# A change to a kernel

A Trainium2 kernel in raw Bass. Each change is traced through the code before it is run; then its result is given, and at the end why.

## The inputs

From the reference program:

~~~python
D_MODEL = 1024
BATCH = 1
SEQ = 256
DEPTH = 2
N_EVEN = (DEPTH + 1) // 2
N_ODD = DEPTH // 2
EPS = 1e-6
GM_GROUPS = 4
GM_CH = D_MODEL // 8
GM_WIDTH = GM_GROUPS * GM_CH
GM_CHUNK = 128
POOL_WINDOWS = (2, 4, 8, 16)
POOL_GROUPS = len(POOL_WINDOWS)
POOL_CH = D_MODEL // 8
POOL_WIDTH = POOL_GROUPS * POOL_CH
POOL_MAXW = max(POOL_WINDOWS)
EVEN_IN = 2 * GM_WIDTH + POOL_WIDTH
EVEN_MIX = GM_WIDTH + POOL_WIDTH
DA_HEADS = D_MODEL // 128
DA_QK_DIM = 64
DA_V_DIM = 2 * DA_QK_DIM
DA_Q_WIDTH = DA_HEADS * 2 * DA_QK_DIM
DA_V_WIDTH = DA_HEADS * DA_V_DIM
ODD_IN = 2 * DA_Q_WIDTH + DA_V_WIDTH
Q_BLOCK = 128
ROPE_THETA = 10000.0
PEER_HEADS = 8
PEER_NKEYS = 128
PEER_EXPERTS = PEER_NKEYS * PEER_NKEYS
PEER_QDIM = 256
PEER_HALF = PEER_QDIM // 2
PEER_TOPK = 16
PEER_TOKEN_BLOCK = 128
DEPTH_2 = 1
N_MEM = 256
D_MIX = D_MODEL
HEAD_DIM = 64
RET_WIDTH = D_MIX // 2
RWKV_WIDTH = D_MIX - RET_WIDTH
RET_HEADS = RET_WIDTH // HEAD_DIM
RWKV_HEADS = RWKV_WIDTH // HEAD_DIM
def setup_inputs(seed=0):
    out = dict(first_inputs(seed))
    for name, value in second_inputs(seed + 1).items():
        if name != "x":
            out[name + "_2"] = value
    return out
def setup_inputs(seed=0):
    import zlib
    import numpy as np
    out = dict(_drawn_inputs(seed))
    spreads = {}
    factors = {'norm_mix': 3.981,
     'norm_ffn': 3.41,
     'ev_g_v': 8.0,
     'ev_b_s': 7.454,
     'ev_pool_scale': 6.049,
     'od_lam_q1': 8.0,
     'od_g_sub': 7.06,
     'ret_gn_w_2': 2.876,
     'ret_gn_b_2': 7.042,
     'rwkv_w_up_2': 8.0,
     'rwkv_a0_2': 3.865,
     'rwkv_a_up_2': 3.745,
     'rwkv_k_k_2': 3.352,
     'rwkv_k_a_2': 2.755,
     'rwkv_gn_w_2': 3.26,
     'rwkv_gn_b_2': 7.379,
     'norm_xattn_2': 8.0,
     'norm_mem_2': 7.089,
     'norm_mlp_2': 5.928}
    for name, (base, spread) in spreads.items():
        noise = np.random.default_rng([zlib.crc32(name.encode()), seed]).standard_normal(out[name].shape)
        drawn = base * np.exp(spread * noise) if base else spread * noise
        out[name] = __import__('jax').numpy.asarray(drawn.astype(out[name].dtype))
    for name, factor in factors.items():
        out[name] = (out[name] * factor).astype(out[name].dtype)
    return out
~~~

## The kernel

This version passes the check below. Parts that the changes do not touch are left out, as marked.

~~~python
import math
import numpy as np
import concourse.bass as bass
from concourse import mybir
F32 = mybir.dt.float32
F32R = mybir.dt.float32r
I32 = mybir.dt.int32
U32 = mybir.dt.uint32
ALU = mybir.AluOpType
ACT = mybir.ActivationFunctionType
AX_X = mybir.AxisListType.X
P = 128
D = 1024
KB = D // P
T = 256
TT = T // P
BANK = 512
RING = 4
HEADS, TOPK, KEYS = 8, 16, 128
CHUNK = 64
# ... lines 21 to 27 left out
def shape_constants():
# ... lines 29 to 40 left out
    parts = [
        ("ident", eye), ("ones", np.ones((P, P))), ("half_ones", same_half), ("rot", rot),
        ("iota", np.tile(p, (P, 1))), ("iota16", np.tile(np.arange(16), (P, 1))),
# ... lines 44 to 48 left out
    at = 0
# ... lines 50 to 73 left out
    before = (s < t) & chunk_same
# ... lines 75 to 85 left out
        self.sem = nc.alloc_semaphore(name)
        self.base = 0
    def at(self, n):
        return n + self.base
    def close(self, raised):
        self.base += raised
# ... lines 92 to 100 left out
        self.tiles, self.count, self.first = tiles, count, first
def view(t, at, n, w):
    return t[:, at:at + n * w].rearrange("p (n w) -> p n w", w=w)
# ... lines 104 to 106 left out
        self.at = sb("pick_at", [P, TT, 2, TOPK], U32)
# ... lines 108 to 118 left out
class Core:
    def __init__(self, nc, dram):
        self.nc, self.dram = nc, dram
        sb = lambda name, shape, dt=F32: nc.alloc_sbuf_tensor(name, shape, dt)
        aligned = lambda: (nc.sbuf_base + 31) // 32 * 32
        def over(name, shape, dt, start):
            return nc.alloc_sbuf_tensor_at(name, shape, dt, offset=start)
        arena_at = aligned()
        self.arena = sb("arena", [P, P * T])
# ... lines 128 to 130 left out
        self.h_low = sb("h_low", [P, KB, T], F32R)
        self.scratch = over("scratch", [P, 2 * KB * T], F32, h_at)
        self.act_high = over("act_high", [P, RING, T], F32R, h_at)
        self.act_low = over("act_low", [P, RING, T], F32R, h_at + RING * T * 4)
        self.hidden_high = over("hidden_high", [P, 32, T], F32R, arena_at + 4 * 10240)
        self.hidden_low = over("hidden_low", [P, 32, T], F32R, arena_at + 4 * 18432)
# ... lines 137 to 146 stand in the diff
        self.gain = sb("gain", [P, 4, KB])
        self.trig = sb("trig", [P, 4, T])
        self.pick = Picks(sb)
        self.bank = [nc.alloc_psum_tensor(f"bank{i}", [P, BANK], F32) for i in range(8)]
        self.flags = {}
        self.segments = []
        self.next_segment = 0
    def sig(self, name):
        if name not in self.flags:
            self.flags[name] = Signal(self.nc, name)
        return self.flags[name]
    def c(self, name):
        a, b = CONST[name]
        return self.const[:, a:b]
    def col(self, name, n=None):
        a, b = COLS[name]
        return self.cols[:, a:b] if n is None else self.cols[:, a + n:a + n + 1]
    def add_segment(self, name):
        tiles = self.dram[name]
        first = self.segments[-1].first + self.segments[-1].count if self.segments else 0
        self.segments.append(Segment(tiles, tiles.shape[0], first))
    def load_tile(self, sp, seg, n, slot):
        sp.wait_ge(self.sig("tiles_used").sem, n + (seg.first + 1))
        sp.dma_start(self.raw[:, slot, :], seg.tiles[n]).then_inc(self.sig(f"slot{slot}_loaded").sem, 16)
# ... lines 171 to 174 left out
    def stream(self, sp, seg, k):
# ... lines 176 to 180 left out
    def take_segment(self):
        k = self.next_segment
        self.next_segment += 1
        return self.segments[k], k
    def make_high(self, act, seg, n, slot):
        act.wait_ge(self.sig(f"slot{slot}_loaded").sem, n * (16 // RING) + 16 * (seg.first // RING + 1))
        self.nc.scalar.activation(self.high[:, slot, :], self.raw[:, slot, :], ACT.Identity) \
            .then_inc(self.sig("high_ready").sem, 1)
    def make_low(self, eng, seg, n, slot):
        eng.wait_ge(self.sig("high_ready").sem, n + (seg.first + slot + 1))
        eng.tensor_tensor(self.low[:, slot, :], self.raw[:, slot, :], self.high[:, slot, :].bitcast(F32), ALU.subtract) \
            .then_inc(self.sig(f"low{slot}_ready").sem, 1)
    def wait_turn(self, pe, seg, turn, slot):
        pe.wait_ge(self.sig(f"low{slot}_ready").sem, turn + (seg.first // RING + 1))
    def paced(self, eng, seg, per_turn, ahead, make, finish, every=1):
        turns = seg.count // per_turn
        for n in range(ahead):
            make(0, n)
        def turn(i, last):
# ... lines 200 to 208 left out
    def norm(self, src, gain, shift, scaled, dst=None):
        nc, sig = self.nc, self.sig
        squared, summed, rooted, step = (sig(n) for n in ("squared", "square_sums", "rooted", "dve_step"))
# ... lines 212 to 214 left out
        with nc.Block() as block:
# ... lines 216 to 237 left out
            def _(pe):
# ... lines 239 to 241 left out
                    mm = nc.tensor.matmul(sums, self.c("ones"), scaled[:, k, :], start=(k == 0), stop=(k == KB - 1))
                mm.then_inc(summed.sem, 1)
# ... lines 244 to 262 left out
    def split(self, src, high, low):
        nc, rounded = self.nc, self.sig("norm_rounded")
        pairs = src.shape[1] // 2
        with nc.Block() as block:
            @block.scalar
            def _(act):
                for n in range(pairs):
                    nc.scalar.activation(high[:, 2 * n:2 * n + 2, :], src[:, 2 * n:2 * n + 2, :], ACT.Identity).then_inc(rounded.sem, 1)
# ... lines 271 to 277 left out
    def product(self, out, slot, rhs, k, start, stop):
        high, low = self.high[:, slot, k * P:(k + 1) * P], self.low[:, slot, k * P:(k + 1) * P]
        skip = not (start or stop)
        mm = None
# ... lines 282 to 284 left out
    def linear(self, engine, take, groups=1, rhs=None):
        nc, sig = self.nc, self.sig
        free, used = sig("bank_free"), sig("tiles_used")
        rhs_high, rhs_low = rhs or (self.h_high, self.h_low)
        seg, k = self.take_segment()
        blocks = seg.count // groups
        per_turn = RING * groups
        with nc.Block() as block:
            @block.sync
            def _(sp):
                self.stream(sp, seg, k)
            @block.tensor
            def _(pe):
                with pe.Fori(0, blocks // RING) as turn:
                    for b in range(RING):
                        pe.wait_ge(free.sem, turn * RING + free.at(b + 1 - RING))
                        for g in range(groups):
                            slot = (b * groups + g) % RING
                            pe.wait_ge(sig(f"low{slot}_ready").sem,
# ... lines 304 to 308 left out
            def take_out(eng):
                def finish(i, t):
                    b = t // groups
                    eng.wait_ge(used.sem, i * per_turn + (seg.first + RING + t + 1))
                    take(i * RING + b, self.bank[b][:, 0:T]).then_inc(free.sem, 1)
                return finish
            def make_high(act):
                return lambda i, t: self.make_high(act, seg, i * per_turn + (t - t % RING), t % RING)
            def make_low(eng, slots):
                def make(i, t):
                    if t % RING in slots:
                        self.make_low(eng, seg, i * per_turn + (t - t % RING), t % RING)
                return make
            nothing = lambda i, t: None
            @block.scalar
            def _(act):
                self.paced(act, seg, per_turn, RING - 1, make_high(act), take_out(act) if engine == "scalar" else nothing, groups)
            @block.vector
            def _(dve):
                self.paced(dve, seg, per_turn, RING - 1, make_low(dve, (0, 2)), take_out(dve) if engine == "vector" else nothing, groups)
            @block.gpsimd
            def _(pool):
                self.paced(pool, seg, per_turn, RING - 1, make_low(pool, (1, 3)), nothing)
# ... lines 332 to 334 left out
    def add_to_x(self, gate=None):
# ... lines 336 to 341 left out
    def load(self, eng, pairs):
        loaded = self.sig("small_loaded")
        for dst, name in pairs:
            eng.dma_start(dst, self.dram[name]).then_inc(loaded.sem, 16)
        eng.wait_ge(loaded.sem, loaded.at(16 * len(pairs)))
        return 16 * len(pairs)
def setup(core):
    nc, sig = core.nc, core.sig
    loaded, step, sined = sig("small_loaded"), sig("dve_step"), sig("angles_ready")
    pos = core.scratch[:, 0:2 * T].bitcast(I32)
    pos_f = view(core.scratch, 2 * T, 2, T)
    turns = core.scratch[:, 4 * T:5 * T]
    angle = view(core.scratch, 5 * T, 4, T)
    n = [0]
    with nc.Block() as block:
        @block.sync
        def _(sp):
            core.first_tiles(sp, 0)
        @block.scalar
        def _(act):
            n[0] = core.load(act, [(core.const[:], "resident"), (core.cols[:], "cols"), (pos, "positions")] +
                             [(core.x[:], "x")])
            nc.scalar.activation(core.gain[:, 0, :], core.col("c"), ACT.Silu)
            act.wait_ge(sined.sem, sined.at(1))
            nc.scalar.activation(core.trig[:], angle, ACT.Sin)
        @block.vector
# ... lines 368 to 375 stand in the diff
            link(nc.vector.tensor_copy(pos_f, pos.rearrange("p (n t) -> p n t", n=2)))
            for which, freq in enumerate(("inv_freq_a", "inv_freq_b")):
                for quarter in range(2):
                    out = angle[:, 2 * which + quarter, :]
                    link(nc.vector.tensor_scalar(out, pos_f[:, which, :], core.c(freq), None, ALU.mult))
                    link(nc.vector.tensor_scalar(turns, out, 1.0 / (2 * math.pi), 0.25 * quarter, ALU.mult, ALU.add))
                    link(nc.vector.tensor_scalar(turns, turns, ROUND, None, ALU.add))
                    link(nc.vector.tensor_scalar(turns, turns, ROUND, None, ALU.subtract))
                    high = 6.28125
                    mid = float(np.float32(np.round((2 * math.pi - high) * 2 ** 20) / 2 ** 20))
                    low = 2 * math.pi - high - mid
# ... lines 387 to 389 left out
                    if quarter:
                        link(nc.vector.tensor_scalar(out, out, math.pi / 2, None, ALU.add))
                    link(nc.vector.tensor_scalar(out, out, 3.1415925, -3.1415925, ALU.min, ALU.max))
            nc.vector.memset(core.scratch[:, 11 * T:11 * T + 1], 0.0).then_inc(sined.sem, 1)
            step.used = link.n
    step.close(step.used)
# ... lines 396 to 473 stand in the diff
        if n % 4 == 3 or n == len(src) - 1:
            mm.then_inc(raised.sem, 1)
def token_major(core, jobs):
    nc, sig = core.nc, core.sig
    turned, kept = sig("turned"), sig("turned_kept")
    groups = []
    for src, dst in jobs:
        blocks = src.shape[1]
# ... lines 482 to 484 left out
    with nc.Block() as block:
        @block.tensor
        def _(pe):
            for n, (src, dst, t, b) in enumerate(groups):
                if n >= 4:
                    pe.wait_ge(kept.sem, kept.at(n - 3))
                transposes(core, pe, [src[:, b + i, t * P:(t + 1) * P] for i in range(4)], [core.bank[n % 4]], turned)
        @block.scalar
        def _(act):
            for n, (src, dst, t, b) in enumerate(groups):
                act.wait_ge(turned.sem, turned.at(n + 1))
                nc.scalar.activation(dst[:, t, b * P:(b + 4) * P], core.bank[n % 4][:], ACT.Identity).then_inc(kept.sem, 1)
    turned.close(len(groups))
    kept.close(len(groups))
def even_mixer(core):
    nc, sig, A = core.nc, core.sig, core.arena
# ... lines 501 to 505 left out
    spatial, bias = view(A, 8192, 4, P), view(A, 8704, 4, P)
# ... lines 507 to 509 left out
    step, loaded = sig("dve_step"), sig("small_loaded")
# ... lines 511 to 515 left out
    with nc.Block() as block:
        @block.sync
        def _(sp):
            n[0] = core.load(sp, [(spatial, "ev_w_s"), (bias, "ev_b_s"), (inv_count, "inv_count"),
                                    (w_pool, "ev_w_pool"), (mask, "even_mask")])
# ... lines 521 to 524 left out
                mm = nc.tensor.matmul(mean, core.c("ones"), v[:, g, :], start=(g == 0), stop=(g == 3))
# ... lines 526 to 528 left out
                mm = nc.tensor.matmul(var, core.c("ones"), squares[:, g, :], start=(g == 0), stop=(g == 3))
            mm.then_inc(vars_.sem, 1)
        @block.scalar
        def _(act):
            nc.scalar.activation(v, v, ACT.Gelu).then_inc(gelus.sem, 1)
            nc.scalar.activation(u, u, ACT.Gelu)
            act.wait_ge(vars_.sem, vars_.at(1))
            nc.scalar.activation(root, var, ACT.Sqrt, bias=core.c("eps"), scale=1.0 / 512).then_inc(rooted.sem, 1)
# ... lines 537 to 589 left out
        def _(act):
            for g in range(4):
                act.wait_ge(pools.sem, pools.at(g + 1))
                nc.scalar.activation(cat[:, 4 + g, :], core.bank[4 + g][:, 0:T], ACT.Identity, scale=core.col("ev_pool_scale", g))
# ... lines 594 to 603 left out
    nc, sig, A = core.nc, core.sig, core.arena
    queries, keys = view(A, 0, 16, T), view(A, 4096, 16, KEYS)
    core.linear("scalar", core.copy_to(queries))
    scored, kept, loaded = sig("keys_scored"), sig("key_scores_kept"), sig("small_loaded")
# ... lines 608 to 610 left out
        def _(sp):
            n[0] = core.load(sp, [(A[:, 4096:4096 + 16 * KEYS], f"peer_keys{layer}")])
# ... lines 613 to 625 left out
        def _(act):
            for g in range(TT * 4):
                act.wait_ge(scored.sem, scored.at(g + 1))
                nc.scalar.activation(core.arena[:, SCORES_AT + g * BANK:SCORES_AT + (g + 1) * BANK], core.bank[g % 4][:], ACT.Identity) \
                    .then_inc(kept.sem, 1)
# ... lines 631 to 633 left out
def peer_scores(core, layer):
    nc, sig = core.nc, core.sig
    used, free, step, picked = sig("tiles_used"), sig("bank_free"), sig("dve_step"), sig("experts_picked")
    seg, k = core.take_segment()
    acts = view(core.arena, 0, P, T)
# ... lines 639 to 642 left out
    with nc.Block() as block:
        @block.sync
        def _(sp):
            core.stream(sp, seg, k)
# ... lines 647 to 657 left out
        def _(pool):
            core.paced(pool, seg, RING, RING - 1, lambda i, t: core.make_low(pool, seg, i * RING + (t - t % RING), t % RING),
                       lambda i, t: None)
        @block.scalar
        def _(act):
            def high(i, t):
# ... lines 664 to 680 left out
        def _(dve):
            link = Chain(step, dve)
            for h in range(HEADS):
# ... lines 684 to 720 left out
                iota = core.c("iota16").unsqueeze(1).to_broadcast([P, 16, 16])
# ... lines 722 to 738 left out
def peer_gates(core, layer):
    nc, sig, b = core.nc, core.sig, core.pick
    exped, gated, turned, step = sig("gates_exped"), sig("gates_ready"), sig("turned"), sig("dve_step")
    gates = b.expo[:].rearrange("p t h k -> p (t h) k")
    total = b.total[:]
    with nc.Block() as block:
        @block.scalar
        def _(act):
            nc.scalar.activation(b.expo[:], b.expo[:], ACT.Exp).then_inc(exped.sem, 1)
        @block.vector
        def _(dve):
# ... lines 750 to 756 left out
            for n in range(3):
                dve.wait_ge(turned.sem, turned.at(n + 1))
                nc.vector.tensor_copy(b.by_pick[:, n, :], core.bank[n][:, 0:T])
        @block.tensor
        def _(pe):
            for n in range(3):
# ... lines 763 to 765 left out
                else:
                    src = [b.chosen[:, n, t, :] for t in range(TT)]
                transposes(core, pe, src, [core.bank[n]], turned)
    step.close(step.used)
    turned.close(3)
    exped.close(1)
# ... lines 772 to 812 stand in the diff
    seg, k = core.take_segment()
    acts = view(core.arena, 0, P, T)
    out = [core.bank[4 + d // 2][:, (d % 2) * T:(d % 2 + 1) * T] for d in range(KB)]
    with nc.Block() as block:
        @block.sync
        def _(sp):
            core.stream(sp, seg, k)
        @block.tensor
        def _(pe):
# ... lines 822 to 824 left out
            with pe.Fori(0, P // RING) as turn:
                for slot in range(RING):
                    core.wait_turn(pe, seg, turn, slot)
                    pe.wait_ge(split.sem, turn * RING + split.at(slot + 1))
# ... lines 829 to 835 left out
            mm.then_inc(summed.sem, 1)
        def high(act):
            def make(i, t):
                core.make_high(act, seg, i * RING + (t - t % RING), t % RING)
                nc.scalar.activation(core.act_high[:, t % RING, :], acts[:, i * RING + t, :], ACT.Identity).then_inc(rounded.sem, 1)
            return make
        @block.scalar
        def _(act):
            def pace(i, t):
                act.wait_ge(used.sem, i * RING + (seg.first + RING + t + 1))
            core.paced(act, seg, RING, RING - 1, high(act), pace)
        @block.vector
        def _(dve):
            def make(i, t):
                dve.wait_ge(rounded.sem, i * RING + rounded.at(t + 1))
                slot = t % RING
                nc.vector.tensor_tensor(core.act_low[:, slot, :], acts[:, i * RING + t, :], core.act_high[:, slot, :].bitcast(F32),
                                        ALU.subtract).then_inc(split.sem, 1)
# ... lines 854 to 856 left out
            dve.wait_ge(summed.sem, summed.at(1))
# ... lines 858 to 860 left out
        def _(pool):
            def make(i, t):
                if t % 2:
                    core.make_low(pool, seg, i * RING + (t - t % RING), t % RING)
            core.paced(pool, seg, RING, RING - 1, make, lambda i, t: None)
# ... lines 866 to 875 left out
def rope(core, src, dst, pairs, cos, sin):
    nc, sig = core.nc, core.sig
    swapped, taken, straight = sig("halves_swapped"), sig("halves_taken"), sig("straight_ready")
    step = sig("dve_step")
# ... lines 880 to 882 left out
    with nc.Block() as block:
        @block.tensor
        def _(pe):
            for n in range(pairs):
                if n >= 4:
                    pe.wait_ge(taken.sem, taken.at(n - 3))
# ... lines 889 to 891 left out
        def _(pool):
            for n in range(pairs):
                nc.gpsimd.tensor_tensor(dst[:, 2 * n:2 * n + 2, :], src[:, 2 * n:2 * n + 2, :], cosb, ALU.mult) \
                    .then_inc(straight.sem, 1)
        @block.vector
        def _(dve):
            link = Chain(step, dve)
            for n in range(pairs):
                dve.wait_ge(swapped.sem, swapped.at(n + 1))
                i = nc.vector.tensor_tensor(side[:, n % 4], core.bank[n % 4][:].rearrange("p (n t) -> p n t", n=2), sinb, ALU.mult)
                i.then_inc(taken.sem, 1)
                dve.wait_ge(taken.sem, taken.at(n + 1))
                dve.wait_ge(straight.sem, straight.at(n + 1))
                part = dst[:, 2 * n:2 * n + 2, :]
# ... lines 906 to 910 left out
def block_rms(core, src, blocks, ones, count, eps, squares, root, centre=None):
    nc, sig = core.nc, core.sig
    step, meaned, squared, summed, rooted = (sig(n) for n in ("dve_step", "mean_ready", "squared", "square_sums", "rooted"))
# ... lines 914 to 916 left out
    with nc.Block() as block:
# ... lines 918 to 928 left out
        def _(act):
            for n in range(banks):
                act.wait_ge(summed.sem, summed.at(n + 1))
                nc.scalar.activation(root_f[:, n * BANK:(n + 1) * BANK], core.bank[4 + n][:], ACT.Sqrt, bias=eps,
                                     scale=1.0 / count).then_inc(rooted.sem, 1)
        @block.vector
        def _(dve):
            link = Chain(step, dve)
            for n in range(banks):
                part = slice(n * BANK, (n + 1) * BANK)
# ... lines 939 to 956 left out
    nc, sig, A = core.nc, core.sig, core.arena
    proj, turned, tokens, o = view(A, 0, 24, T), view(A, 6144, 16, T), view(A, 10240, 2, 8 * P), view(A, 12288, 8, T)
# ... lines 959 to 964 left out
    product, gain = A[:, 22164:22164 + 64], A[:, 22228:22229]
# ... lines 966 to 968 left out
    step, loaded, act_step = sig("dve_step"), sig("small_loaded"), sig("lam_exped")
# ... lines 970 to 972 left out
        def _(sp):
            n[0] = core.load(sp, [(mask, "attn_mask"), (lam, "od_lam")])
# ... lines 975 to 987 left out
        def _(act):
            act.wait_ge(sig("lam_summed").sem, sig("lam_summed").at(1))
            nc.scalar.activation(minus_lam[:, 0:2], minus_lam[:, 0:2], ACT.Exp).then_inc(act_step.sem, 1)
# ... lines 991 to 994 left out
    scored, peaked, exped, weighed, flipped, kept, mixed = (sig(x) for x in (
        "heads_scored", "heads_peaked", "heads_exped", "heads_weighed", "heads_flipped", "flips_kept", "heads_mixed"))
# ... lines 997 to 1088 left out
        def _(dve):
            nc.vector.scalar_tensor_tensor(out=o, in0=o, scalar=gain, in1=root, op0=ALU.mult, op1=ALU.mult)
# ... lines 1091 to 1093 left out
    core.norm(core.x, core.col(gain), None, view(core.arena, 0, 8, T), dst=core.x)
# ... lines 1095 to 1101 left out
    nc, sig, A = core.nc, core.sig, core.arena
    proj, turned, tokens = view(A, 0, 31, T), view(A, 10496, 8, T), view(A, 12544, 2, 4 * P)
# ... lines 1104 to 1111 left out
        def _(sp):
            n[0] = core.load(sp, [(A[:, 13568:13568 + 8 * 384], "decay")])
# ... lines 1114 to 1138 left out
        def _(act):
            for b in range(4):
                act.wait_ge(mixed.sem, mixed.at(2 * b + 2))
                nc.scalar.activation(y[:, b, :], core.bank[4 + b][:, 0:T], ACT.Identity)
# ... lines 1143 to 1147 left out
    gated, step = sig("gate_activated"), sig("dve_step")
    with nc.Block() as block:
        @block.scalar
        def _(act):
            nc.scalar.activation(squares, proj[:, 12:16], ACT.Silu).then_inc(gated.sem, 1)
# ... lines 1153 to 1163 left out
    nc, sig, A = core.nc, core.sig, core.arena
    proj, cat = view(A, 0, 31, T), view(A, 20736, 8, T)
    step, act_step = sig("dve_step"), sig("act_step")
# ... lines 1167 to 1170 left out
    low = proj[:, 28]
# ... lines 1172 to 1176 left out
        def _(sp):
            n[0] = core.load(sp, [(up, "rwkv_up"), (g_up, "rwkv_g_up"), (g_up_tail, "rwkv_g_up_tail")])
# ... lines 1179 to 1194 left out
    sig_w, a, gate, kk, squares, norm = area(0), area(2), area(3), area(4), area(5), area(6)
# ... lines 1196 to 1218 left out
        def _(dve):
            for b in range(4):
                nc.vector.tensor_scalar(kk[:, b, :], k[:, b, :], core.col("rwkv_k_k_2", b), None, ALU.mult)
    hidden.close(1)
    sums.close(4)
    squared, summed, rooted = sig("squared"), sig("square_sums"), sig("rooted")
# ... lines 1225 to 1230 left out
        def _(sp):
            cols[0] = core.load(sp, [(reset, "reset")])
# ... lines 1233 to 1250 left out
        def _(pe):
            pe.wait_ge(squared.sem, squared.at(1))
            for i in range(2):
                mm = nc.tensor.matmul(core.bank[i][:], core.c("half_ones"), flat(squares)[:, i * BANK:(i + 1) * BANK], start=True, stop=True)
            mm.then_inc(summed.sem, 1)
        @block.scalar
        def _(act):
            act.wait_ge(summed.sem, summed.at(1))
            for i in range(2):
                j = nc.scalar.activation(flat(norm)[:, i * BANK:(i + 1) * BANK], core.bank[i][:], ACT.Sqrt)
            j.then_inc(rooted.sem, 1)
# ... lines 1262 to 1266 left out
    upto, before, inverse, rest = area(7), area(8), area(9), area(10)
    a_in, b_out, k_out, r_in, b_end, k_end = area(5), area(6), area(9), area(7), area(11), area(12)
    logs = area(13)
    chunks = lambda x: x.rearrange("p n (c t) -> p (n c) t", t=CHUNK)
# ... lines 1271 to 1292 left out
        def _(act):
            act.wait_ge(exped.sem, exped.at(1))
            for dst, src, scale in ((upto, decay_sum, 1.0), (before, before, 1.0), (inverse, decay_sum, -1.0), (rest, rest, 1.0)):
                nc.scalar.activation(dst, src, ACT.Exp, scale=scale).then_inc(exped.sem, 1)
# ... lines 1297 to 1312 left out
        def _(sp):
            n[0] = core.load(sp, [(core.scratch[:, 2048:2048 + 8 * P], "rwkv_masks")])
# ... lines 1315 to 1340 left out
            def _(pool):
                for g in range(8):
                    nc.gpsimd.tensor_copy(inv[:, g, :], core.c("ident"))
                    nc.gpsimd.tensor_copy(inv_T[:, g, :], core.c("ident"))
# ... lines 1345 to 1439 left out
    part = lambda h: slice(64 * (h % 2), 64 * (h % 2) + 64)
# ... lines 1441 to 1500 left out
def cross_attention(core):
    nc, sig, A = core.nc, core.sig, core.arena
    scratch, mem, q, kv = view(A, 0, 8, T), view(A, 2048, 8, T), view(A, 4096, 8, T), view(A, 6144, 16, T)
# ... lines 1504 to 1506 left out
    loaded, step = sig("small_loaded"), sig("dve_step")
# ... lines 1508 to 1512 left out
        def _(sp):
            n[0] = core.load(sp, [(mem, "mem")])
# ... lines 1515 to 1518 left out
    scored, peaked, exped, weighed, flipped, kept, mixed, mixed_taken = (sig(x) for x in (
        "heads_scored", "heads_peaked", "heads_exped", "heads_weighed", "heads_flipped", "flips_kept", "heads_mixed", "mixed_taken"))
    scale = 1.0 / 16
    with nc.Block() as block:
        @block.tensor
        def _(pe):
# ... lines 1525 to 1533 left out
            for h in range(4):
# ... lines 1535 to 1544 left out
                pe.wait_ge(kept.sem, kept.at(h + 1))
# ... lines 1546 to 1554 left out
        def _(dve):
            link = Chain(step, dve)
            for h in range(4):
                dve.wait_ge(scored.sem, scored.at(h + 1))
                link(nc.vector.tensor_reduce(small[:, 0:2], core.bank[h % 2][:].rearrange("p (i m) -> p i m", i=2), AX_X, ALU.max))
                nc.vector.tensor_scalar(small[:, 2:4], small[:, 0:2], -scale, None, ALU.mult).then_inc(peaked.sem, 1)
# ... lines 1561 to 1568 left out
        def _(act):
            for h in range(5):
                if h < 4:
# ... lines 1572 to 1574 left out
                    for i in range(2):
                        j = nc.scalar.activation(probs[:, 2 * (h % 2) + i, :], core.bank[h % 2][:, i * T:(i + 1) * T], ACT.Exp,
                                                 bias=small[:, 2 + i:3 + i], scale=scale, accum_out=small[:, 4 + i:5 + i])
                    j.then_inc(exped.sem, 1)
                if h >= 1:
                    act.wait_ge(mixed.sem, mixed.at(h))
                    nc.scalar.activation(o[:, 2 * h - 2:2 * h, :], core.bank[4 + (h - 1) % 2][:].rearrange("p (b t) -> p b t", b=2),
                                         ACT.Identity).then_inc(mixed_taken.sem, 1)
                if h < 4:
                    act.wait_ge(flipped.sem, flipped.at(h + 1))
                    s = slice(2 * (h % 2), 2 * (h % 2) + 2)
                    nc.scalar.activation(probs_T[:, s, :], core.bank[2 + h % 2][:].rearrange("p (m t) -> p m t", m=2),
                                         ACT.Identity).then_inc(kept.sem, 1)
# ... lines 1588 to 1592 left out
def mlp(core):
# ... lines 1594 to 1597 left out
    def squared_relu(n, bank):
        part = hidden[:, n, :]
        nc.vector.tensor_scalar(part, bank, 0.0, None, ALU.max).then_inc(positive.sem, 1)
# ... lines 1601 to 1607 left out
def column_blocks(w):
    k, n = w.shape
    w = w.reshape(k // D, KB, P, n // P, P).transpose(3, 0, 2, 1, 4)
    return np.ascontiguousarray(w.reshape(-1, P, KB * P))
def columns(*vectors):
# ... lines 1613 to 1615 left out
def layouts(i):
# ... lines 1617 to 1620 left out
        at = COLS_AT[0]
# ... lines 1622 to 1626 left out
    for layer in range(2):
# ... lines 1628 to 1637 left out
    mu = np.asarray(i["rwkv_mu_2"]).reshape(-1)
    add("rwkv_mu_2", mu[:14 * P])
    add("rwkv_mu_tail", np.concatenate([mu[14 * P:]] * 4))
    out["cols"] = np.ascontiguousarray(np.concatenate(names, axis=1))
    out["x"] = tokens_last(i["x"])
    out["mem"] = tokens_last(i["mem_2"])
# ... lines 1644 to 1651 stand in the diff
        out[f"peer_v{layer}"] = np.ascontiguousarray(i["peer_v"][layer].reshape(P, P, D))
    out["ev_w_in"] = column_blocks(i["ev_w_in"][0])
    out["ev_w_s"] = np.ascontiguousarray(i["ev_w_s"][0].transpose(2, 0, 1))
    out["ev_b_s"] = np.ascontiguousarray(np.tile(i["ev_b_s"].reshape(1, 4, P), (P, 1, 1)))
    out["ev_w_pool"] = np.ascontiguousarray(i["ev_w_pool"][0].transpose(1, 0, 2))
    out["ev_w_out"] = column_blocks(i["ev_w_out"][0])
# ... lines 1658 to 1664 left out
    out["rwkv_g_up"] = np.ascontiguousarray(i["rwkv_g_up_2"][0][:P])
    out["rwkv_g_up_tail"] = np.ascontiguousarray(i["rwkv_g_up_2"][0][P:])
    out["w_out_2"] = column_blocks(i["w_out_2"][0])
    out["xattn_w_q"] = column_blocks(i["xattn_w_q_2"][0])
    out["xattn_w_kv"] = column_blocks(i["xattn_w_kv_2"][0])
    out["xattn_w_o"] = column_blocks(i["xattn_w_o_2"][0])
# ... lines 1671 to 1683 stand in the diff
    ("norm1", lambda core: mixer_norm(core, 1)),
    ("odd", odd_mixer),
    ("peer1", lambda core: peer(core, 1)),
    ("first_end", lambda core: norm_in_place(core, "final_norm")),
    ("norm2", lambda core: core.norm(core.x, core.col("norm_mix_2"), None, view(core.arena, 0, 8, T))),
    ("second_mixer", second_mixer),
# ... lines 1690 to 1692 left out
def store(core, out):
    nc = core.nc
    stored = core.sig("stored")
    with nc.Block() as block:
        @block.sync
        def _(sp):
            sp.dma_start(out, core.x[:]).then_inc(stored.sem, 16)
            sp.wait_ge(stored.sem, 16)
def program(nc, dram, out, steps=STEPS, source=None):
    core = Core(nc, dram)
    for name in SEGMENTS:
        core.add_segment(name)
    for _, step in steps:
# ... lines 1706 to 1710 left out
def kernel(**inputs):
# ... lines 1712 to 1716 left out
    arrays, dram = {}, {}
    for name, a in layouts({k: _np.asarray(v) for k, v in inputs.items()}).items():
        arrays[f"{name}_dram"] = a
        dram[name] = nc.dram_tensor(f"{name}_dram", a.shape, _mybir.dt.from_np(a.dtype), kind="ExternalInput").ap()
# ... lines 1721 to 1724 left out
~~~

## The check

Each version is built for the chip and then run in the instruction-level simulator with its race detector on. The run must end, and the outputs must be finite and agree with the reference within bounds. A version can fail by a data race, a semaphore race, a deadlock, NaN or inf, wrong values, a read of memory that it has not written, or a refusal by the build. The simulator fills memory that was never written with NaN and refuses most reads of bytes that still belong to an earlier tile.

## Change 1, to the kernel above

~~~diff
--- before.py
+++ after.py
@@ -137,10 +137,11 @@
         raw_at = aligned()
         self.raw = sb("weight_raw", [P, RING, KB * P])
         self.low = over("weight_low", [P, RING, KB * P], F32R, raw_at)
+        high_at = aligned()
         self.high = sb("weight_high", [P, RING, KB * P], F32R)
+        self.spare = over("spare", [P, RING, KB * P], F32, high_at)
         self.work = sb("work", [P, 512])
-        self.c_high = sb("c_high", [P, KB], F32R)
-        self.c_low = sb("c_low", [P, KB], F32R)
+        self.silu = sb("silu", [P, KB])
         self.const = sb("const", [P, dram["resident"].shape[1]])
         self.cols = sb("cols", [P, dram["cols"].shape[1]])
         self.mod = sb("mod", [P, 2, 48])
@@ -368,8 +369,11 @@
         def _(dve):
             link = Chain(step, dve)
             nc.vector.memset(core.scratch[:, 9 * T:9 * T + 1], 0.0).then_inc(sig("bank_free").sem, RING)
-            nc.vector.memset(core.scratch[:, 14 * T:14 * T + 1], 0.0).then_inc(sig("row_ready").sem, 1)
-            nc.vector.memset(core.scratch[:, 12 * T:12 * T + 1], 0.0).then_inc(sig("gates_taken").sem, 2)
+            for i, name in enumerate(("next_row_kept", "next_row_turned", "next_block_used")):
+                nc.vector.memset(core.scratch[:, 15 * T + i:15 * T + i + 1], 0.0).then_inc(sig(name).sem, 1)
+            for i, name in enumerate(("chunk_used", "row_kept", "row_turned")):
+                nc.vector.memset(core.scratch[:, 14 * T + i:14 * T + i + 1], 0.0).then_inc(sig(name).sem, 4)
+            nc.vector.memset(core.scratch[:, 12 * T:12 * T + 1], 0.0).then_inc(sig("gates_taken").sem, 4)
             nc.vector.memset(core.scratch[:, 13 * T:13 * T + 1], 0.0).then_inc(sig("gates_spread").sem, 2)
             nc.vector.memset(core.scratch[:, 10 * T:10 * T + 1], 0.0).then_inc(sig("tiles_used").sem, RING)
             dve.wait_ge(loaded.sem, loaded.at(16 * 4))
@@ -396,78 +400,77 @@
     sined.close(1)
     loaded.close(n[0])
     sig("bank_free").close(RING)
-    sig("row_ready").close(1)
-def modulation(core, layer):
+def modulation_blocks(core, pe, tiles, row):
+    mm = None
+    for n, tile in enumerate(tiles):
+        for c in range(KB):
+            mm = core.nc.tensor.matmul(row[0:1, n * P:(n + 1) * P], core.silu[:, c:c + 1], tile[:, c * P:(c + 1) * P],
+                                       start=(c == 0), stop=(c == KB - 1))
+    return mm
+def row_to_columns(core, link, row, turned, mod, first, blocks):
+    nc = core.nc
+    link(nc.vector.transpose(turned[0:32, 0:blocks * P], row[0:32, 0:blocks * P]))
+    parts = turned[0:32, 0:blocks * P].rearrange("p (n g i) -> p n g i", n=blocks, g=4)
+    for g in range(4):
+        i = nc.vector.tensor_copy(mod[32 * g:32 * g + 32, bass.ds(first, blocks)], parts[:, :, g, 0])
+    return i
+def modulation_gains(core, dve, link, layer):
+    nc = core.nc
+    mod = core.mod[:, layer, :]
+    link(nc.vector.tensor_tensor(mod, mod, core.col(f"ada_b{layer}"), ALU.add))
+    for which, name in enumerate(("norm_mix", "norm_ffn")):
+        scale = mod[:, (3 * which + 1) * KB:(3 * which + 2) * KB]
+        link(nc.vector.scalar_tensor_tensor(out=core.gain[:, 2 * layer + which, :], in0=scale, scalar=1.0,
+                                            in1=core.col(f"{name}{layer}"), op0=ALU.add, op1=ALU.mult))
+def modulation(core):
     nc, sig = core.nc, core.sig
-    used, step, silu_kept, silu_split = sig("tiles_used"), sig("dve_step"), sig("silu_kept"), sig("silu_split")
-    row_taken, row_ready, column_ready = sig("row_taken"), sig("row_ready"), sig("column_ready")
-    seg, k = core.take_segment()
-    silu = core.work[:, 256:256 + KB]
-    rows = core.scratch[0:1, 0:2 * BANK].rearrange("p (b n) -> p b n", b=2)
-    columns = core.bank[4]
-    mod = core.mod[:, layer, :]
-    chunks = seg.count // RING
+    step, silu_kept, used, summed, kept, turned_ = (sig(n) for n in (
+        "dve_step", "silu_kept", "chunk_used", "row_ready", "row_kept", "row_turned"))
+    chunks = 48 // 4
+    tiles = core.dram["ada_w0"].rearrange("(q n) p c -> q p n c", n=4)
+    buffers = [core.arena[:, 4096 * b:4096 * (b + 1)].rearrange("p (n c) -> p n c", n=4) for b in range(4)]
+    rows = core.scratch[0:32, 0:4 * BANK].rearrange("p (b n) -> p b n", b=4)
+    turned = core.scratch[0:32, 4 * BANK:5 * BANK]
     with nc.Block() as block:
         @block.sync
         def _(sp):
-            core.stream(sp, seg, k)
-        @block.scalar
-        def _(act):
-            nc.scalar.activation(silu, core.col("c"), ACT.Silu).then_inc(silu_kept.sem, 1)
-            act.wait_ge(silu_kept.sem, silu_kept.at(1))
-            nc.scalar.activation(core.c_high[:], silu, ACT.Identity).then_inc(silu_kept.sem, 1)
-            def finish(i, t):
-                if t == RING - 1:
-                    act.wait_ge(used.sem, i * RING + (seg.first + RING + t + 1))
-                    nc.scalar.activation(rows[:, 0, :], core.bank[0][0:1, :], ACT.Identity).then_inc(row_ready.sem, 1)
-                    act.wait_ge(row_taken.sem, i + row_taken.at(1))
-                    nc.scalar.activation(mod[:, bass.ds(i * RING, RING)], columns[:, 0:RING], ACT.Identity).then_inc(column_ready.sem, 1)
-            core.paced(act, seg, RING, RING - 1, lambda i, t: core.make_high(act, seg, i * RING + (t - t % RING), t % RING), finish)
-        def lows(slots):
-            def make(eng):
-                def one(i, t):
-                    if t % RING in slots:
-                        core.make_low(eng, seg, i * RING + (t - t % RING), t % RING)
-                core.paced(eng, seg, RING, RING - 1, one, lambda i, t: None)
-            return make
-        block.gpsimd(lows((1, 3)))
+            with sp.Fori(0, chunks // 4) as turn:
+                for b in range(4):
+                    sp.wait_ge(used.sem, turn * 4 + used.at(b + 1))
+                    sp.dma_start(buffers[b], tiles[turn * 4 + b]).then_inc(sig(f"chunk{b}_loaded").sem, 16)
+        @block.scalar
+        def _(act):
+            nc.scalar.activation(core.silu[:], core.col("c"), ACT.Silu).then_inc(silu_kept.sem, 1)
+            act.wait_ge(sig("rows_cleared").sem, 1)
+            with act.Fori(0, chunks // 4) as turn:
+                for b in range(4):
+                    act.wait_ge(summed.sem, turn * 4 + summed.at(b + 1))
+                    act.wait_ge(turned_.sem, turn * 4 + turned_.at(b + 1))
+                    nc.scalar.activation(rows[0:1, b, :], core.bank[b][0:1, :], ACT.Identity).then_inc(kept.sem, 1)
         @block.tensor
         def _(pe):
-            pe.wait_ge(silu_split.sem, silu_split.at(1))
-            with pe.Fori(0, chunks) as turn:
-                pe.wait_ge(row_ready.sem, turn + row_ready.at(0))
-                for slot in range(RING):
-                    core.wait_turn(pe, seg, turn, slot)
-                    for j in range(2):
-                        c = 2 * slot + j
-                        high, low = (w[:, slot, j * BANK:(j + 1) * BANK] for w in (core.high, core.low))
-                        for i, (x, w) in enumerate(((core.c_high, high), (core.c_low, high), (core.c_high, low))):
-                            mm = nc.tensor.matmul(core.bank[0][0:1, :], x[:, c:c + 1], w, start=(c + i == 0), stop=(c == KB - 1 and i == 2))
-                    mm.then_inc(used.sem, 1)
-                pe.wait_ge(row_ready.sem, turn + row_ready.at(1))
-                for j in range(4):
-                    mm = nc.tensor.matmul(columns[:, j:j + 1], rows[:, 0, j * P:(j + 1) * P], core.c("ones")[0:1, 0:1],
-                                          start=True, stop=True)
-                mm.then_inc(row_taken.sem, 1)
+            pe.wait_ge(silu_kept.sem, silu_kept.at(1))
+            with pe.Fori(0, chunks // 4) as turn:
+                for b in range(4):
+                    pe.wait_ge(sig(f"chunk{b}_loaded").sem, turn * 16 + 16)
+                    pe.wait_ge(kept.sem, turn * 4 + kept.at(b + 1))
+                    modulation_blocks(core, pe, [buffers[b][:, n] for n in range(4)], core.bank[b]).then_inc(summed.sem, 1)
+                    nc.tensor.matmul(core.bank[7][0:1, 0:1], core.silu[:, 0:1], core.silu[:, 0:1], start=True, stop=True) \
+                        .then_inc(used.sem, 1)
         @block.vector
         def _(dve):
             link = Chain(step, dve)
-            dve.wait_ge(silu_kept.sem, silu_kept.at(2))
-            nc.vector.tensor_tensor(core.c_low[:], silu, core.c_high[:].bitcast(F32), ALU.subtract).then_inc(silu_split.sem, 1)
-            lows((0, 2))(dve)
-            dve.wait_ge(column_ready.sem, column_ready.at(chunks))
-            link(nc.vector.tensor_tensor(mod, mod, core.col(f"ada_b{layer}"), ALU.add))
-            for which, name in enumerate(("norm_mix", "norm_ffn")):
-                scale = mod[:, (3 * which + 1) * KB:(3 * which + 2) * KB]
-                link(nc.vector.scalar_tensor_tensor(out=core.gain[:, 2 * layer + which, :], in0=scale, scalar=1.0,
-                                                    in1=core.col(f"{name}{layer}"), op0=ALU.add, op1=ALU.mult))
+            nc.vector.memset(rows, 0.0).then_inc(sig("rows_cleared").sem, 1)
+            for n in range(chunks):
+                dve.wait_ge(kept.sem, kept.at(4 + n + 1))
+                link(row_to_columns(core, link, rows[:, n % 4, :], turned, core.mod[:, 0, :], 4 * n, 4))
+                nc.vector.memset(core.work[:, 500:501], 0.0).then_inc(turned_.sem, 1)
+            modulation_gains(core, dve, link, 0)
             step.used = link.n
     step.close(step.used)
-    silu_kept.close(2)
-    silu_split.close(1)
-    row_ready.close(chunks)
-    row_taken.close(chunks)
-    column_ready.close(chunks)
+    silu_kept.close(1)
+    for s in (used, summed, kept, turned_):
+        s.close(chunks)
 def transposes(core, pe, src, dst_banks, raised):
     for n, block in enumerate(src):
         mm = core.nc.tensor.transpose(dst_banks[n // 4][:, (n % 4) * P:(n % 4 + 1) * P], block, core.c("ident"))
@@ -772,41 +775,109 @@
     gated.close(1)
 def peer_weigh(core, layer):
     nc, sig, b = core.nc, core.sig, core.pick
-    onehots, spread, taken = sig("onehots_ready"), sig("gates_spread"), sig("gates_taken")
+    seconds, firsts, spread, taken = (sig(n) for n in ("seconds_ready", "firsts_ready", "gates_spread", "gates_taken"))
+    distant, negated, step = sig("distances_ready"), sig("firsts_negated"), sig("dve_step")
     acts = view(core.arena, 0, P, T)
     first, second, gate = (b.by_pick[:, n, :] for n in range(3))
-    hot = view(core.scratch, 0, 16, P)
+    hot_first, hot_second = view(core.scratch, 0, 8, P), view(core.scratch, 1024, 8, P)
     iota = core.c("iota")
-    turns = T // 8
-    with nc.Block() as block:
-        @block.vector
-        def _(dve):
-            with dve.Fori(0, turns) as turn:
-                for g in range(2):
-                    dve.wait_ge(spread.sem, turn * 2 + spread.at(g + 1))
+    turns, groups = T // 16, 4
+    beside = layer == 0
+    row_summed, row_kept, row_turned, block_used = (sig(n) for n in ("next_row_ready", "next_row_kept", "next_row_turned", "next_block_used"))
+    blocks = [core.spare[:, n, :] for n in range(3)]
+    row, turned = core.scratch[0:32, 2048:2048 + 3 * P], core.scratch[0:32, 2560:2560 + 3 * P]
+    with nc.Block() as block:
+        def scatter(turn):
+            parts = turned.rearrange("p (n g i) -> p n g i", n=3, g=4)
+            for g in range(4):
+                i = nc.vector.tensor_copy(core.mod[32 * g:32 * g + 32, 1, bass.ds(turn * 3, 3)], parts[:, :, g, 0])
+            return i
+        if beside:
+            @block.sync
+            def _(sp):
+                with sp.Fori(0, turns) as turn:
+                    for n in range(3):
+                        sp.wait_ge(block_used.sem, turn + block_used.at(1))
+                        sp.dma_start(blocks[n], core.dram["ada_w1"][turn * 3 + n]).then_inc(sig(f"next_block{n}_loaded").sem, 16)
+        @block.scalar
+        def _(act):
+            act.wait_ge(negated.sem, negated.at(1))
+            with act.Fori(0, turns) as turn:
+                for g in range(groups):
+                    act.wait_ge(spread.sem, turn * groups + spread.at(g + 1))
+                    part = hot_first[:, 4 * (g % 2):4 * (g % 2) + 4, :]
                     for u in range(4):
-                        token = turn * 8 + 4 * g + u
-                        nc.vector.tensor_scalar(hot[:, 4 * g + u, :], iota, first[:, bass.ds(token, 1)], None, ALU.is_equal)
-                        i = nc.vector.tensor_scalar(hot[:, 8 + 4 * g + u, :], iota, second[:, bass.ds(token, 1)],
-                                                    gate[:, bass.ds(token, 1)], ALU.is_equal, ALU.mult)
-                    i.then_inc(onehots.sem, 1)
-                for g in range(2):
-                    dve.wait_ge(spread.sem, turn * 2 + spread.at(g + 3))
-                    part = acts[:, :, bass.ds(turn * 8 + 4 * g, 4)]
-                    nc.vector.tensor_tensor(part, part, core.bank[g][:].rearrange("p (u i) -> p i u", u=4), ALU.mult) \
-                        .then_inc(taken.sem, 1)
+                        i = nc.scalar.activation(part[:, u, :], iota, ACT.Abs, bias=first[:, bass.ds(turn * 16 + 4 * g + u, 1)])
+                    i.then_inc(distant.sem, 1)
+                    act.wait_ge(distant.sem, turn * groups + distant.at(g + 1))
+                    nc.scalar.activation(part, part, ACT.Relu, bias=core.c("ones")[:, 0:1], scale=-1.0).then_inc(firsts.sem, 1)
+                if beside:
+                    act.wait_ge(row_summed.sem, turn + row_summed.at(1))
+                    act.wait_ge(row_turned.sem, turn + row_turned.at(1))
+                    nc.scalar.activation(row[0:1, :], core.bank[5][0:1, 0:3 * P], ACT.Identity).then_inc(row_kept.sem, 1)
+        @block.vector
+        def _(dve):
+            link = Chain(step, dve)
+            link(nc.vector.memset(row, 0.0))
+            nc.vector.tensor_scalar(first, first, -1.0, None, ALU.mult).then_inc(negated.sem, 1)
+            step.used = link.n
+            def onehots(turn, g):
+                dve.wait_ge(spread.sem, turn * groups + spread.at(g + 1))
+                for u in range(4):
+                    token = turn * 16 + 4 * g + u
+                    i = nc.vector.tensor_scalar(hot_second[:, 4 * (g % 2) + u, :], iota, second[:, bass.ds(token, 1)],
+                                                gate[:, bass.ds(token, 1)], ALU.is_equal, ALU.mult)
+                i.then_inc(seconds.sem, 1)
+            def weigh(turn, g):
+                dve.wait_ge(spread.sem, turn * groups + spread.at(g + 3))
+                part = acts[:, :, bass.ds(turn * 16 + 4 * g, 4)]
+                nc.vector.tensor_tensor(part, part, core.bank[g][:].rearrange("p (u i) -> p i u", u=4), ALU.mult) \
+                    .then_inc(taken.sem, 1)
+            onehots(0, 0)
+            def turn_body(turn, last):
+                for g in range(groups):
+                    if not (last and g == groups - 1):
+                        onehots(turn, g + 1)
+                    weigh(turn, g)
+            with dve.Fori(0, turns - 1) as turn:
+                turn_body(turn, False)
+                if beside:
+                    dve.wait_ge(row_kept.sem, turn + row_kept.at(1))
+                    nc.vector.transpose(turned, row).then_inc(row_turned.sem, 1)
+                    dve.wait_ge(row_turned.sem, turn + row_turned.at(2))
+                    scatter(turn)
+            turn_body(turns - 1, True)
+            if beside:
+                dve.wait_ge(row_kept.sem, row_kept.at(turns))
+                nc.vector.transpose(turned, row).then_inc(row_turned.sem, 1)
+                dve.wait_ge(row_turned.sem, row_turned.at(turns + 1))
+                link(scatter(turns - 1))
+                modulation_gains(core, dve, link, 1)
+                step.used = link.n
         @block.tensor
         def _(pe):
             with pe.Fori(0, turns) as turn:
-                for g in range(2):
-                    pe.wait_ge(onehots.sem, turn * 2 + onehots.at(g + 1))
-                    pe.wait_ge(taken.sem, turn * 2 + taken.at(g + 1))
+                for g in range(groups):
+                    pe.wait_ge(seconds.sem, turn * groups + seconds.at(g + 1))
+                    pe.wait_ge(firsts.sem, turn * groups + firsts.at(g + 1))
+                    pe.wait_ge(taken.sem, turn * groups + taken.at(g + 1))
                     for u in range(4):
-                        mm = nc.tensor.matmul(core.bank[g][:, u * P:(u + 1) * P], hot[:, 8 + 4 * g + u, :],
-                                              hot[:, 4 * g + u, :], start=True, stop=True)
+                        mm = nc.tensor.matmul(core.bank[g][:, u * P:(u + 1) * P], hot_second[:, 4 * (g % 2) + u, :],
+                                              hot_first[:, 4 * (g % 2) + u, :], start=True, stop=True)
                     mm.then_inc(spread.sem, 1)
-    for s in (onehots, spread, taken):
-        s.close(2 * turns)
+                    if beside and g < 3:
+                        pe.wait_ge(sig(f"next_block{g}_loaded").sem, turn * 16 + 16)
+                        if g == 0:
+                            pe.wait_ge(row_kept.sem, turn + row_kept.at(0))
+                        mm = modulation_blocks(core, pe, [blocks[g]], core.bank[5][:, g * P:(g + 1) * P])
+                        if g == 2:
+                            mm.then_inc(row_summed.sem, 1)
+                            nc.tensor.matmul(core.bank[7][0:1, 0:1], core.silu[:, 0:1], core.silu[:, 0:1], start=True, stop=True) \
+                                .then_inc(block_used.sem, 1)
+    step.close(step.used)
+    negated.close(1)
+    for s in (seconds, firsts, spread, taken, distant):
+        s.close(turns * groups)
 def peer_output(core, layer):
     nc, sig = core.nc, core.sig
     used, summed, rounded, split = sig("tiles_used"), sig("experts_summed"), sig("act_rounded"), sig("act_split")
@@ -1644,8 +1715,7 @@
     out["positions"] = np.ascontiguousarray(np.tile(np.concatenate(
         [i["positions"].reshape(1, T), i["positions_2"].reshape(1, T)], axis=1), (P, 1)))
     for layer in range(2):
-        w = i["ada_w"][layer].reshape(RING, 2, P, 12, BANK).transpose(3, 0, 2, 1, 4)
-        out[f"ada_w{layer}"] = np.ascontiguousarray(w.reshape(-1, P, KB * P))
+        out[f"ada_w{layer}"] = column_blocks(i["ada_w"][layer])
         out[f"peer_w_q{layer}"] = column_blocks(i["peer_w_q"][layer].reshape(D, -1))
         out[f"peer_keys{layer}"] = np.ascontiguousarray(i["peer_sub_keys"][layer].transpose(3, 0, 1, 2)).reshape(P, -1)
         out[f"peer_u{layer}"] = column_blocks(i["peer_u"][layer].T)
@@ -1671,13 +1741,12 @@
     out["mlp_w_up"] = column_blocks(i["mlp_w_up_2"][0])
     out["mlp_w_down"] = column_blocks(i["mlp_w_down_2"][0])
     return out
-SEGMENTS = ["ada_w0", "ada_w1", "ev_w_in", "ev_w_out", "peer_w_q0", "peer_u0", "peer_v0", "od_w_in", "od_w_out",
+SEGMENTS = ["ev_w_in", "ev_w_out", "peer_w_q0", "peer_u0", "peer_v0", "od_w_in", "od_w_out",
             "peer_w_q1", "peer_u1", "peer_v1", "w_in_2", "w_out_2", "xattn_w_q", "xattn_w_kv", "xattn_w_o",
             "mlp_w_up", "mlp_w_down"]
 STEPS = [
     ("setup", setup),
-    ("ada0", lambda core: modulation(core, 0)),
-    ("ada1", lambda core: modulation(core, 1)),
+    ("modulation", modulation),
     ("norm0", lambda core: mixer_norm(core, 0)),
     ("even", even_mixer),
     ("peer0", lambda core: peer(core, 0)),
~~~

### Trace

1. Hunks in order.
 - Core: adds `spare`, an F32 view over `weight_high`, and `silu` [128, 8]; drops `c_high` and `c_low`.
 - Setup primes: `next_row_kept`, `next_row_turned`, `next_block_used` by 1; `chunk_used`, `row_kept`, `row_turned` by 4; `gates_taken` by 4 instead of 2. The `row_ready` prime and its close go.
 - Modulation: one call, layer 0, F32 matmuls from four arena buffers into banks 0-3, a DVE transpose, copies into `mod`.
 - `peer_weigh`: four groups per turn, 16 turns; first one-hots move to ScalarE; at layer 0 it also computes modulation layer 1 through `spare`, bank 5 and `row`/`turned` in scratch.
 - Host: `ada_w` goes through `column_blocks`; the two segments leave `SEGMENTS`; STEPS has one modulation.

2. Layout. `column_blocks` of a 1024 by 6144 matrix gives 48 tiles [128, 1024] in which column c*128+j is w[c*128+p, n*128+j]. `core.silu[:, c:c+1]` against `tile[:, c*P:(c+1)*P]` over eight c gives row block n. Each `start=(c == 0)` clears the bank's bits, but earlier blocks of that row are finished sums by then. The PSUM page says that only bits are cleared, so those sums stay.

3. Modulation counts. Chunk n loads at `chunk_used` >= n+1 with prime 4, so chunk 4 needs one PE increment, which follows chunk 0's matmuls. PE waits `row_kept` >= n+1, prime 4: chunk 4 needs chunk 0's row taken out of bank 0. ScalarE waits `row_ready` >= n+1, unprimed now, and `row_turned` >= n+1, prime 4. VectorE waits `kept.at(4 + n + 1)`: n=0 needs 5, which only the first ScalarE take-out gives; n=11 needs 16 = 4+12. This reader counts the prime. No fault here.

4. Transpose shape. `turned[i, 32k]` is row element 32k+i, and `parts[:, :, g, 0]` is [32, 4], going to partitions 32g. Rows 1-31 were cleared by `nc.vector.memset(rows, 0.0)`, and ScalarE waits `rows_cleared` before writing row 0. No unwritten byte is read.

5. Segments. `first_tiles(sp, 0)` now prefetches `ev_w_in` into `raw`, which modulation leaves alone. Both removed segments had 48 tiles, so every `first` falls by 96, a multiple of RING; the slot formulas hold.

6. Does `spare` clash with `high`? `make_high` runs inside a segment's own block, and `peer_weigh` takes no segment. The prefetch lands in `raw`. Closed.

7. One-hot counts. `gates_spread` has prime 2. Group g waits `spread` >= 4*turn+g+1, meaning group g-2 has been multiplied, so half `g % 2` is free. `weigh` waits g+3, meaning group g itself is done. `taken` has prime 4: turn 1, g=0 needs 5, the first `weigh`. ScalarE's in-place Relu waits `distant`. For an integer distance, 1 - d under Relu is exactly one or zero. `first` is negated before `negated` is raised. The last turn skips the extra `onehots`: 1 + 15*4 + 3 = 64 raises of `seconds`, matching `turns * groups`.

8. Now the layer 1 row, with every base 0: the lines after `step.close(step.used)` in setup close only `sined`, `loaded` and `bank_free`, so `next_row_kept` has base 0 and value 1 from its prime.
 - `block_used`: SP waits turn+1, prime 1. Turn 1 needs one PE raise. Consistent.
 - `next_row_turned`: ScalarE waits turn+1, prime 1; VectorE waits turn+2 after its own raise; the end waits 17 = 1+16. Consistent.
 - `next_row_kept`: PE waits `turn + row_kept.at(0)`, VectorE waits `turn + row_kept.at(1)`, the end waits `row_kept.at(turns)` = 16. These are the counts of an unprimed semaphore; with the prime the total is 17.

9. Does the early PE wait matter? At turn t, PE may pass with only t-1 rows kept. But before that it waits `firsts.at(g + 1)` at 4t+1, raised by ScalarE's Relu of turn t, group 0, which stands behind turn t-1's row take-out on ScalarE, a strict FIFO queue by the Trainium skill's PSUM page, and which has also waited on its own `distant`. Bank 5 is therefore read before it is rewritten. That consumer is rescued by another wait.

10. Is VectorE rescued likewise? At turn 0 it reaches `dve.wait_ge(row_kept.sem, turn + row_kept.at(1))`, a wait for 1, which the setup memset already meets. Then `nc.vector.transpose(turned, row)` reads `row`. The write it needs is `nc.scalar.activation(row[0:1, :], core.bank[5][0:1, 0:3 * P], ...)`, ScalarE's last act of turn 0, after `row_summed` >= 1 and `row_turned` >= 1 (already primed).
 What has VectorE waited on by then? `weigh(0, 3)` waits `spread` >= 6, i.e. group 3's matmuls. Those wait `firsts` >= 4, ScalarE's Relu of group 3, which precedes the row take-out. `onehots(0, 4)` waits only 5. So nothing VectorE has seen comes after the take-out, and ScalarE does not wait on the transpose. Write and read of `row[0:1]` are unordered.

11. Later trips. Turn 7: VectorE waits 8 = prime + 7 raises, so turn 6's row is guaranteed and turn 7's is not. ScalarE's turn 7 write needs `row_turned` >= 8, turn 6's transpose, which orders it after the older read only. Last: waits 16 = prime + 15 raises, so turn 14's row; the transpose for turn 15 races again. On every trip the transpose and that turn's take-out are unordered.

12. Consequence in values. PE issues the row matmuls before group 3's, so ScalarE often writes in time and the numbers may come out right. If the transpose wins, `mod` columns receive zeros or the previous turn's row. Either way no semaphore orders the pair.

13. Other points. `turned` is rewritten by the next transpose after the unlinked `scatter`; between them `seconds` goes to PE and comes back through `spread`, so this is ordered. Nothing hangs, since every count on the row path can be reached. Growth in SBUF is small.

14. Weighing: one fault stands, met in layer 0's `peer_weigh` at turn 0. The prime on `next_row_kept` lets VectorE read `row` without waiting for ScalarE's write. The missing order holds on every schedule, whereas wrong values depend on timing. The forecast is a data race on the scratch row.

Verdict before the run: it fails with a data race (chance of passing: 5 in 100).

### Result

The version failed with a data race.

~~~text
RaceCondition: Single-core race (core 0)
READ(scratch_49) without proper synchronization with prior op WRITE(scratch_49) which is Activation instruction #416, but this READ is only synchronized with Activation instructions through #415.
Prior Instruction I-3044 : ACT Activation wait:S[next_row_turned]>=R[Activation_tmp_3040] out=[dt.float32@scratch_49_set+2048:[[4096, 1], [1, 384]]] in=[dt.float32@bank5_set:[[512, 1], [1, 384]], 0, 1, 0] func=ActivationFunctionType.Identity  update:S[next_row_kept]++1
Current Instruction I-3321 : DVE StreamTranspose wait:S[next_row_kept]>=R[DVE_tmp_3318] out=[dt.float32@scratch_49_set+2560:[[4096, 32], [1, 384]]] in=[dt.float32@scratch_49_set+2048:[[4096, 32], [1, 384]]]  update:S[next_row_turned]++1
~~~

## Trying a fix

Steps 8 and 10 found it: READ I-3321 is the transpose of `row`, WRITE I-3044 (Activation #416) the take-out, and synchronization stops at #415. The prime on `next_row_kept` satisfies VectorE's count early; removing it corrects both VectorE waits and PE's `at(0)` wait together.

~~~diff
--- before.py
+++ after.py
@@ -370,5 +370,5 @@
             link = Chain(step, dve)
             nc.vector.memset(core.scratch[:, 9 * T:9 * T + 1], 0.0).then_inc(sig("bank_free").sem, RING)
-            for i, name in enumerate(("next_row_kept", "next_row_turned", "next_block_used")):
+            for i, name in enumerate(("next_row_turned", "next_block_used")):
                 nc.vector.memset(core.scratch[:, 15 * T + i:15 * T + i + 1], 0.0).then_inc(sig(name).sem, 1)
             for i, name in enumerate(("chunk_used", "row_kept", "row_turned")):
~~~

Turn t's transpose now needs t+1 take-outs, and the last needs 16. PE's wait for t at turn t covers every older read of bank 5, starting with zero at turn 0. ScalarE's take-out depends only on PE's third block and the previous transpose, both reachable, so no deadlock follows. `next_row_turned` keeps its needed prime. The remaining risk is a later fault, such as in the layer 1 gains or in left-out lines. Chance of passing: 87 in 100.

The patched version passed the check.

The run confirms that the build, race detector and values pass without the prime on `next_row_kept`; the patched version was not run on a chip. The patch cures the fault and gives up nothing of the change. "Depends only" in the forecast is false: ScalarE's take-out also stands behind its `spread` and `distant` waits. Keeping the prime and adding `sig("next_row_kept").close(1)` in setup would mend the counts too.

## Why change 1 failed

Unless another wait already gives the order, a wait for data must count past any prime, or its base must be moved by the prime. The kernel before the change did the latter for its modulation row: setup primed `row_ready` by 1 and then called `sig("row_ready").close(1)`, so `row_ready.at(1)` still required a real take-out.

A run on a chip could go wrong: the Trainium skill's architecture page says engines synchronize only through semaphores. A transpose that won would give zeros or the previous row; how often that happens was not measured.

The trace in hindsight. Step 8 found the miscount, and steps 10 and 11 decided the case by showing that nothing else orders the read. Recounted, the numbers in these steps hold, as do the 64 raises of `seconds` in step 7. One remark in step 13 is off: by the printed lines SBUF does not grow, since `silu` replaces both `c_high` and `c_low` and `spare` lies over `weight_high`; the verdict does not rest on it. The result confirms the race. The patched version supports the counts of steps 3 and 7, whose lines it keeps. Step 12's wrong values were not observed. Steps 5 and 6 lean partly on the left-out lines of `first_tiles` and `stream`.

To carry over. When a semaphore gets a prime in setup and its base is not moved by it, recount every reader: one that frees a buffer may use up the prime, while one that needs data just written must wait for the prime plus that write, unless another wait already orders it after the write.
